# A change to a kernel

A Trainium2 kernel in raw Bass. Each change is traced through the code before it is run; then its result is given, and at the end why.

## The inputs

From the reference program:

~~~python
D_MODEL = 1024
BATCH = 1
SEQ = 256
DEPTH = 2
N_A = DEPTH // 2
N_B = DEPTH - N_A
N_DENSE = (DEPTH + 1) // 2
N_MOE = DEPTH // 2
HEAD_DIM = 128
N_HEADS_A = D_MODEL // HEAD_DIM
N_KV_HEADS_A = 2
GROUP_A = N_HEADS_A // N_KV_HEADS_A
N_IDX_HEADS = 8
IDX_DIM = 64
MAX_TOPK = 256
N_HEADS_B = D_MODEL // HEAD_DIM
ROPE_THETA = 500000.0
ROT_FRAC = 4
Q_BLOCK = 128
NORM_EPS = 1e-6
D_FF = 2816
N_EXPERTS = 8
TOP_K_EXPERTS = 2
A_Q = N_HEADS_A * HEAD_DIM
A_K = N_KV_HEADS_A * HEAD_DIM
A_V = N_KV_HEADS_A * HEAD_DIM
A_QI = N_IDX_HEADS * IDX_DIM
A_KI = IDX_DIM
A_WI = N_IDX_HEADS
A_IN = A_Q + A_K + A_V + A_QI + A_KI + A_WI
A_SPLITS = (A_Q, A_Q + A_K, A_Q + A_K + A_V, A_Q + A_K + A_V + A_QI, A_Q + A_K + A_V + A_QI + A_KI)
KV_B = 2 * N_HEADS_B * HEAD_DIM
kernel_name = "yoco_dsa_stickbreaking_moe_block"
_drawn_inputs = setup_inputs
def setup_inputs(seed: int = 0) -> dict:
    key = jax.random.key(seed)
    ks = iter(jax.random.split(key, 32))
    def w(shape, fan_in):
        return jax.random.normal(next(ks), shape, jnp.float32) * (fan_in ** -0.5)
    def gain(shape):
        return 1.0 + 0.02 * jax.random.normal(next(ks), shape, jnp.float32)
    return {
        "x": jax.random.normal(next(ks), (BATCH, SEQ, D_MODEL), jnp.float32),
        "a_norm_w": gain((N_A, D_MODEL)),
        "a_w_in": w((N_A, D_MODEL, A_IN), D_MODEL),
        "a_q_norm_w": gain((N_A, HEAD_DIM)),
        "a_k_norm_w": gain((N_A, HEAD_DIM)),
        "a_w_out": w((N_A, A_Q, D_MODEL), A_Q),
        "kv_norm_w": gain((D_MODEL,)),
        "kv_w": w((D_MODEL, KV_B), D_MODEL),
        "b_norm_w": gain((N_B, D_MODEL)),
        "b_w_q": w((N_B, D_MODEL, N_HEADS_B * HEAD_DIM), D_MODEL),
        "b_w_out": w((N_B, N_HEADS_B * HEAD_DIM, D_MODEL), N_HEADS_B * HEAD_DIM),
        "ffn_norm_w": gain((DEPTH, D_MODEL)),
        "dense_w_gate_up": w((N_DENSE, D_MODEL, 2 * D_FF), D_MODEL),
        "dense_w_down": w((N_DENSE, D_FF, D_MODEL), D_FF),
        "moe_router_w": w((N_MOE, D_MODEL, N_EXPERTS), D_MODEL),
        "moe_w_gate_up": w((N_MOE, N_EXPERTS, D_MODEL, 2 * D_FF), D_MODEL),
        "moe_w_down": w((N_MOE, N_EXPERTS, D_FF, D_MODEL), D_FF),
    }
def setup_inputs(seed=0):
    import zlib
    import numpy as np
    out = dict(_drawn_inputs(seed))
    spreads = {}
    factors = {'a_q_norm_w': 3.475, 'a_k_norm_w': 3.697, 'kv_norm_w': 2.736, 'b_norm_w': 3.362}
    for name, (base, spread) in spreads.items():
        noise = np.random.default_rng([zlib.crc32(name.encode()), seed]).standard_normal(out[name].shape)
        drawn = base * np.exp(spread * noise) if base else spread * noise
        out[name] = __import__('jax').numpy.asarray(drawn.astype(out[name].dtype))
    for name, factor in factors.items():
        out[name] = (out[name] * factor).astype(out[name].dtype)
    return out
~~~

## The kernel

This version passes the check below. Parts that the changes do not touch are left out, as marked.

~~~python
import concourse.bass as bass
from concourse import mybir
from concourse.alu_op_type import AluOpType as ALU
from contextlib import ExitStack
P = 128
TOK = 256
NT = TOK // P
DM = 1024
KD = DM // P
HD = 128
NH = 8
NKV = 2
# ... lines 13 to 19 left out
STEPS = F // FSTEP
NEXP = 8
SLOTS = 96
CHUNKS = -(-TOK // SLOTS)
JOBS = NEXP * CHUNKS
# ... lines 25 to 30 left out
NO_SLOT = -1.0e4
K_ID, K_BEFORE, K_AFTER, K_ONES, K_IMASK, K_SLOT, K_COS, K_SIN = 0, 128, 256, 384, 512, 768, 864, 896
K_EPS, K_ROW, K_TOKEN = 928, 929, 945
K_END = 947
NORM_A, NORM_F0, NORM_F1, NORM_KV, NORM_B = range(5)
T_IN, T_OUT, T_DENSE = 0, 5, 7
T_BQ, T_BK, T_BV, T_BO = T_DENSE + STEPS, T_DENSE + STEPS + 2, T_DENSE + STEPS + 4, T_DENSE + STEPS + 6
# ... lines 38 to 40 left out
def program(nc, x, a_norm_w, a_w_in, a_q_norm_w, a_k_norm_w, a_w_out, kv_norm_w, kv_w, b_norm_w,
# ... lines 42 to 45 left out
    AX = mybir.AxisListType
    ctx = ExitStack()
    with ctx:
        def sb(name, shape, dt=f32):
            return ctx.enter_context(nc.sbuf_tensor(name, shape, dt))
        def sem(name):
            return ctx.enter_context(nc.semaphore(name))
# ... lines 53 to 59 left out
        h = sb("h", [P, NT, DM])
        u = sb("u", [P, NT, DM])
        uT_hi = sb("uT_hi", [P, KD, TOK], f32r)
        uT_lo = sb("uT_lo", [P, KD, TOK], f32r)
# ... lines 64 to 71 stand in the diff
        nw = sb("nw", [P, 5 * KD])
        qk_w = sb("qk_w", [P, 2, HD])
        router = sb("router", [P, KD, NEXP])
        mean_sq = sb("mean_sq", [P, 4, NT, 2])
        rs = sb("rs", [P, 4, NT])
        one_out = sb("one_out", [1, 1])
# ... lines 78 to 81 left out
        rt = sb("rt", [P, 10, NT, NEXP])
        slot_of = sb("slot_of", [P, NT, JOBS + 1])
        gate_of = sb("gate_of", [P, NT, JOBS + 1])
        n_last_job = sb("n_last_job", [P, 1], i32)
# ... lines 86 to 91 left out
        ident, before, after = cst[:, K_ID:K_ID + P], cst[:, K_BEFORE:K_BEFORE + P], cst[:, K_AFTER:K_AFTER + P]
        ones, imask = cst[:, K_ONES:K_ONES + P], cst[:, K_IMASK:K_IMASK + 2 * P]
        eps = cst[:, K_EPS:K_EPS + 1]
        slot_no = cst[:, K_SLOT:K_SLOT + SLOTS]
# ... lines 96 to 119 left out
        bias = [take(128), take(256)]
# ... lines 121 to 132 left out
        d_raw = work[:, 1024:2048].rearrange("p (b f c) -> p b f c", b=2, f=2)
        d_hi = hid_hi[:, :].rearrange("p (f c) -> p f c", f=2)
        d_lo = hid_lo[:, :].rearrange("p (f c) -> p f c", f=2)
        m_hid = work[0:SLOTS, 0:1024].rearrange("p (b c) -> p b c", b=2)
# ... lines 137 to 143 stand in the diff
        m_u_lo = uT_lo[:, :, :].rearrange("p k t -> p (k t)")[:, 0:KD * SLOTS]
        m_hT_hi = hid_hi[:, 0:4 * SLOTS].rearrange("p (f c) -> p f c", f=4)
        m_hT_lo = hid_lo[:, 0:4 * SLOTS].rearrange("p (f c) -> p f c", f=4)
        y_first = u
        m_x = u[0:SLOTS, 0, :]
# ... lines 149 to 154 stand in the diff
        first_in = sem("first_in")
        up_in = [sem(f"up_in{s}") for s in range(RING)]
# ... lines 157 to 163 stand in the diff
        uT_ps, uT_h, uT_l = sem("uT_ps"), sem("uT_h"), sem("uT_l")
        proj_ps, proj_sb = sem("proj_ps"), sem("proj_sb")
# ... lines 166 to 172 left out
        res_ps = sem("res_ps")
        dve_chain = sem("dve_chain")
        silu_done, hid_raw, hid_h, hid_l = sem("silu_done"), sem("hid_raw"), sem("hid_h"), sem("hid_l")
        bk_sb, bq_sb = sem("bk_sb"), sem("bq_sb")
# ... lines 177 to 185 stand in the diff
        e_gather, e_u, e_u_h, e_u_l = sem("e_gather"), sem("e_u"), sem("e_u_h"), sem("e_u_l")
        e_scatter, e_added, out_done = sem("e_scatter"), sem("e_added"), sem("out_done")
# ... lines 188 to 192 left out
        u_ready, u_out, m_x_in, e_token_ps, e_token = (sem(n) for n in ("u_ready", "u_out", "m_x_in", "e_token_ps", "e_token"))
# ... lines 194 to 330 left out
        def _(pe):
            def uT_blocks(n):
                src = h if n in (0, 3) else u
                for t in range(NT):
                    if n == 0:
                        pe.wait_ge(x_in, 16 * NT)
                    elif n == 3:
                        pe.wait_ge(h_done, 11 + t)
                    else:
                        pe.wait_ge(u_done, NT * (n - 1) + t + 1)
                    for k in range(KD):
                        c = 256 * (k % 2) + P * t
                        mm = pe.transpose(bank[4 + k // 2][:, c:c + P], src[:, t, P * k:P * k + P], ident)
                        if t == NT - 1 and k % 2 == 1:
                            mm.then_inc(uT_ps, 1)
            def product(ps, a_hi, a_lo, b_hi, b_lo, start, stop, shared=False):
                pe.matmul(ps, a_hi, b_hi, start=start, stop=False, skip_group_check=shared)
                pe.matmul(ps, a_hi, b_lo, start=False, stop=False, skip_group_check=shared)
                return pe.matmul(ps, a_lo, b_hi, start=False, stop=stop, skip_group_check=shared)
            def token_columns(n, t, ps, cols=512):
                hi, lo = (buffer(b, n, 4 * cols).rearrange("p (k c) -> p k c", k=4) for b in (up_hi, up_lo))
                for j in range(4):
                    k = 4 * (n % 2) + j
# ... lines 354 to 362 stand in the diff
                        if t == 0 and n % 2 == 1:
                            mm.then_inc(res_ps, 1)
                    mm.then_inc(up_used, 1)
            pe.wait_ge(consts_in, 16)
            pe.wait_ge(rows_in, 16 * 4)
            pe.transpose(bank[0][:, 0:5 * KD], norm_rows[:, :], ident[0:5 * KD, 0:5 * KD]).then_inc(nw_ps, 1)
            uT_blocks(0)
            def project(j, halves=(0, 1)):
                cols = IN_COLS[j][1]
                for n in (2 * j + half for half in halves):
                    pe.wait_ge(up_l, n + 1)
                    if n < 2:
                        pe.wait_ge(uT_l, 2 * n + 2)
# ... lines 376 to 384 left out
                    mm.then_inc(up_used, 1)
# ... lines 386 to 516 left out
            def values(m):
# ... lines 518 to 525 left out
                mm.then_inc(up_used, 1)
# ... lines 527 to 538 left out
            values(3)
            sticks_after(3)
# ... lines 541 to 574 stand in the diff
                mm.then_inc(e_gather, 1)
            def tile_free(k, i):
# ... lines 577 to 582 left out
                elif tile >= 3 and tile % 2 == 1:
                    pe.wait_ge(e_silu, k * GROUPS + (seen + tile // 2))
                elif tile >= 4:
# ... lines 586 to 592 stand in the diff
                hi, lo = (buffer(b, p, 2048).rearrange("p (k c) -> p k c", k=4) for b in (up_hi, up_lo))
                for j in range(4):
                    c = slice(SLOTS * (4 * p + j), SLOTS * (4 * p + j + 1))
                    mm = product(bank[tile_bank[i % STEPS % 3]][0:SLOTS, :], m_u_hi[:, c], m_u_lo[:, c],
                                 hi[:, j, :], lo[:, j, :], p == 0 and j == 0, p == 1 and j == 3)
                mm.then_inc(up_used, 1)
# ... lines 599 to 606 left out
            def expert_dn(k, i):
                for f in range(2):
# ... lines 609 to 611 left out
                    if i % STEPS == 0 and f == 0:
                        pe.wait_ge(e_y_act, k + (i // STEPS + 1))
                        pe.wait_ge(e_y_dve, k + (i // STEPS + 1))
# ... lines 615 to 621 left out
            def iteration(k, i, last=False):
# ... lines 623 to 629 left out
                if i == 6 and last:
                    pe.wait_ge(e_pick, k + 1)
                    pe.wait_ge(e_u, k + 1)
# ... lines 633 to 637 left out
                if i == 5 and not last:
                    pe.wait_ge(e_u, k + 1)
                    slot_tokens(k + 1)
                if i >= DN_LATE and (i - DN_LATE < STEPS or not last):
                    expert_dn(k, i - DN_LATE)
# ... lines 643 to 650 stand in the diff
                job(k)
            pe.wait_ge(jobs_known, 1)
            last_job = pe.value_load(n_last_job[0:1, 0:1], min_val=NEXP - 1, max_val=JOBS - 1)
# ... lines 654 to 658 left out
            for half in range(2):
                pe.wait_ge((e_y_act, e_y_dve)[half], last_job + 2)
                c = slice(512 * half, 512 * half + 512)
                pe.matmul(pair[2][:, c], m_pickT[:, 0:P], m_y[:, c], start=True, stop=True).then_inc(e_scatter, 1)
            for half in range(2):
                c = slice(512 * half, 512 * half + 512)
                pe.matmul(pair[0][:, c], m_pickT[:, P:TOK], m_y[:, c], start=True, stop=True).then_inc(e_scatter, 1)
        @block.scalar
        def _(act):
            for r, w in ((NORM_A, a_norm_w), (NORM_F0, ffn_norm_w), (NORM_KV, kv_norm_w.unsqueeze(0))):
                n = KD * w.shape[0]
                act.dma_start(norm_rows[KD * r:KD * r + n, :], w.rearrange("l (k c) -> (l k) c", c=P)).then_inc(rows_in, 16)
            act.dma_start(qk_w[:, 0, :], a_q_norm_w[0].partition_broadcast(P)).then_inc(qkw_in, 16)
            act.dma_start(qk_w[:, 1, :], a_k_norm_w[0].partition_broadcast(P)).then_inc(qkw_in, 16)
            act.dma_start(router[:, :, :], moe_router_w[0].rearrange("(k p) e -> p k e", p=P)).then_inc(router_in, 16)
            def copy(out_, in_, scale=1.0):
                return act.activation(out_, in_, ACT.Copy, scale=scale)
            def up_piece(n):
# ... lines 677 to 680 left out
                if n >= 2:
                    act.wait_ge(up_used, n - 1)
                cols = piece_cols(n)
                copy(buffer(up_hi, n, 4 * cols), raw_piece(n, cols)).then_inc(up_h, 1)
            def dn_piece(n):
                if n % 2 == 0:
                    act.wait_ge(dn_in[(n // 2) % RING], dn_arrived(n // 2))
# ... lines 688 to 705 stand in the diff
                for t in range(NT):
                    act.wait_ge(ms_done, NT * n + t + 1)
                    act.activation(rs[:, n, t:t + 1], rs[:, n, t:t + 1], ACT.Sqrt).then_inc(root_done, 1)
            def uT_part(ready, norm):
                for b in range(4):
                    act.wait_ge(uT_ps, ready + b + 1)
                    for k in (2 * b, 2 * b + 1):
                        c = 256 * (k % 2)
                        e = copy(uT_hi[:, k, :], bank[4 + b][:, c:c + TOK], nw[:, KD * norm + k:KD * norm + k + 1])
                    e.then_inc(uT_h, 1)
            def output_part(n, ps):
                act.wait_ge(o_ps, n + 1)
                copy(uT_hi[:, 4 * (n % 2):4 * (n % 2) + 4, :], pair[ps][:, :].rearrange("p (i t) -> p i t", i=4)).then_inc(o_h, 1)
# ... lines 719 to 737 left out
            def qk_root_mean(g):
                act.wait_ge(proj_sb, (6, 8, 10)[g])
                for m, (t, i, v) in enumerate(heads(g)):
                    e = act.activation(sq[:, HD * m:HD * m + HD], v, ACT.Square, scale=HD ** -0.5,
                                       accum_out=qk_rs[:, g, t, i:i + 1])
# ... lines 743 to 770 left out
            for n in range(2):
                copy(qiT[:, 2 * n:2 * n + 2, :], bank[4 + n].rearrange("p (j t) -> p j t", j=2)).then_inc(idx_T_sb, 1)
            copy(kiT, bank[6][:, 0:TOK]).then_inc(idx_T_sb, 1)
# ... lines 774 to 781 left out
            qk_root_mean(1)
# ... lines 783 to 790 stand in the diff
                copy(dst, ps.rearrange("p (i t) -> p i t", i=2)).then_inc(qk_T_sb, 1)
# ... lines 792 to 800 left out
            for g in range(3):
                act.wait_ge(probT_ps, g + 1)
                if g == 0:
                    copy(probT[:, :, 0:P], pair[0][:, :].rearrange("p (i s) -> p i s", i=8)).then_inc(probT_sb, 1)
                else:
                    copy(probT[:, 4 * (g - 1):4 * g, P:], pair[g][:, :].rearrange("p (i s) -> p i s", i=4)).then_inc(probT_sb, 1)
# ... lines 807 to 814 left out
            for i in range(STEPS):
# ... lines 816 to 821 left out
                gate = pair[i % 2][:, :].rearrange("p (f c) -> p f c", f=2)[:, :, 0:TOK]
# ... lines 823 to 860 left out
            def values_copy(half):
                for t in range(NT):
                    if t == 0:
                        act.wait_ge(v_ps, half + 1)
                    else:
                        act.wait_ge(up_used, 2 * (T_BV + half + 1))
                    copy(v_b[:, t, 512 * half:512 * half + 512], bank[6 + t]).then_inc(v_sb, 1)
# ... lines 868 to 883 left out
            up_piece(2 * T_BO + 2)
            up_piece(2 * T_BO + 3)
            def up_half(k, i, p):
                if p == 0:
# ... lines 888 to 902 stand in the diff
                act.wait_ge(up_used, job_piece(T_MOE, 0, 0, k))
                copy(m_u_hi, m_u).then_inc(e_u_h, 1)
            def dn_step(k, i):
                for p in range(2):
# ... lines 907 to 909 left out
                    copy(buffer(dn_hi, p, DM), ffn_dn((STEPS + i % STEPS) % RING)[:, p, :]).then_inc(dn_h, 1)
            def silu_step(k, g):
                act.wait_ge(up_used, job_piece(T_MOE, STEPS * (g // GROUPS) + 2 * (g % GROUPS), 2, k))
# ... lines 913 to 915 left out
            def hidden_step(k, g):
                act.wait_ge(e_hT, k * GROUPS + (g + 1))
                n = hidden_blocks(g)
                copy(m_hT_hi[:, 0:n, :], bank[6][:, 0:n * SLOTS].rearrange("p (f c) -> p f c", f=n)).then_inc(e_hT_h, 1)
            def result(k):
                act.wait_ge(dn_used, job_piece(STEPS, STEPS, 0, k))
                act.wait_ge(y_saved, k + 1)
                copy(m_y[:, 0:512], bank[2][0:SLOTS, :]).then_inc(e_y_act, 1)
            def iteration(k, i, last=False):
# ... lines 925 to 939 left out
                if i == 7 and last:
                    act.wait_ge(e_pickT, 1)
                    copy(m_pickT, bank[5][0:SLOTS, 0:TOK]).then_inc(e_pickT_sb, 1)
            def job(k, last=False):
# ... lines 944 to 950 stand in the diff
                job(k)
            act.wait_ge(jobs_known, 1)
            last_job = act.value_load(n_last_job[0:1, 0:1], min_val=NEXP - 1, max_val=JOBS - 1)
# ... lines 954 to 958 left out
        def _(pool):
# ... lines 960 to 971 left out
            pool.memset(m_y, 0.0).then_inc(y_zero, 1)
            pool.wait_ge(y_zero, 1)
            pool.dma_start(y_rows[(NEXP - 1) * SLOTS:, :].rearrange("(j s) c -> s j c", s=SLOTS),
                           m_y.unsqueeze(1).to_broadcast([SLOTS, JOBS - NEXP + 1, DM])).then_inc(y_cleared, 16)
# ... lines 976 to 993 left out
            for t in range(NT):
                pool.wait_ge(u_ready, t + 1)
                pool.dma_start(u_rows[P * t:P * t + P, :], u[:, t, :]).then_inc(u_out, 16)
# ... lines 997 to 1004 stand in the diff
            then_next(pool.tensor_tensor(row, rank, expert_row, ALU.add))
            for c in range(1, CHUNKS):
                then_next(pool.tensor_scalar(spare, rank, SLOTS * c - NO_SLOT, float((NEXP - 1) * SLOTS), ALU.is_ge, ALU.mult))
                then_next(pool.tensor_tensor(row, row, spare, ALU.add))
# ... lines 1009 to 1022 left out
            then_next(pool.tensor_tensor(second_row, second_row, first_row, ALU.add))
            then_next(pool.tensor_scalar(rows_i[:, 0, :].unsqueeze(2), first_row, NO_SLOT, None, ALU.add))
            then_next(pool.tensor_scalar(rows_i[:, 1, :].unsqueeze(2), second_row, NO_SLOT, None, ALU.add))
# ... lines 1026 to 1032 stand in the diff
                pool.wait_ge(e_y_dve, k + 2)
                pool.dma_start(y_rows[bass.ds(k * SLOTS, SLOTS), :], m_y).then_inc(y_out, 16)
# ... lines 1035 to 1044 left out
            pool.wait_ge(e_gather, last_job + 1)
# ... lines 1046 to 1056 left out
        def _(dve):
            marks = [0]
            def mark(ins):
                marks[0] += 1
                ins.then_inc(dve_chain, 1)
                return marks[0]
            def reads(n):
                dve.wait_ge(dve_chain, n)
            def rstd(n, t):
                dve.wait_ge(sumsq, 4 * n + NT + t + 1)
                dve.scalar_tensor_tensor(rs[:, n, t:t + 1], mean_sq[:, n, t, 0:1], EPS, mean_sq[:, n, t, 1:2], ALU.add, ALU.add)\
                   .then_inc(ms_done, 1)
                dve.wait_ge(root_done, NT * n + t + 1)
                return dve.reciprocal(rs[:, n, t:t + 1], rs[:, n, t:t + 1])
            def normalise(n):
                for t in range(NT):
                    reads(mark(rstd(n, t)))
                    dve.tensor_scalar(u[:, t, :], h[:, t, :], rs[:, n, t:t + 1], None, ALU.mult).then_inc(u_done, 1)
            def up_piece(n):
                cols = piece_cols(n)
                dve.wait_ge(up_h, n + 1)
                dve.tensor_tensor(buffer(up_lo, n, 4 * cols), raw_piece(n, cols), buffer(up_hi, n, 4 * cols).bitcast(f32),
                                  ALU.subtract).then_inc(up_l, 1)
            def dn_piece(n):
                dve.wait_ge(dn_h, n + 1)
                dve.tensor_tensor(buffer(dn_lo, n, DM), ffn_dn((n // 2) % RING)[:, n % 2, :],
                                  buffer(dn_hi, n, DM).bitcast(f32), ALU.subtract).then_inc(dn_l, 1)
            def uT_part(m, norm):
                for b in range(4):
                    dve.wait_ge(uT_h, 4 * m + b + 1)
                    for k in (2 * b, 2 * b + 1):
                        c = 256 * (k % 2)
                        last = dve.scalar_tensor_tensor(uT_lo[:, k, :], bank[4 + b][:, c:c + TOK],
                                                        nw[:, KD * norm + k:KD * norm + k + 1],
                                                        uT_hi[:, k, :].bitcast(f32), ALU.mult, ALU.subtract)
                    last.then_inc(uT_l, 1)
            def output_part(n, ps):
                dve.wait_ge(o_h, n + 1)
# ... lines 1095 to 1109 stand in the diff
                c = cos[:, :, 0:16:step].unsqueeze(2).to_broadcast(shape)
                s = sin[:, :, 0:16:step].unsqueeze(2).to_broadcast(shape)
                tmp = rope_tmp
                t1, t2, t3, t4 = (tmp[:, 256 * j:256 * j + NT * n * half].rearrange("p (t n f) -> p t n f", t=NT, n=n)
# ... lines 1114 to 1122 left out
            dve.tensor_copy(nw[:, :], bank[0][:, 0:5 * KD]).then_inc(nw_done, 1)
# ... lines 1124 to 1127 left out
            for t in range(NT):
                rstd(0, t).then_inc(rs_done, 1)
# ... lines 1130 to 1186 left out
            for t in range(NT):
                reads(done[t])
                own = bias[t][:, P * t:P * t + P]
                done[t] = mark(dve.tensor_tensor(own, own, imask[:, P:2 * P], ALU.add))
            qk_rotate(1)
            qk_reciprocal(2)
# ... lines 1193 to 1201 stand in the diff
                prob, r, n, t = group(g)
                dve.wait_ge(logits_ps, g + 1)
                reads(done[t])
# ... lines 1205 to 1210 left out
                dve.tensor_reduce(soft[:, 0, r:r + n], prob, AX.X, ALU.max, negate=True).then_inc(rowmax_done, 1)
# ... lines 1212 to 1222 left out
            dve.wait_ge(h_done, 4)
# ... lines 1224 to 1263 left out
            def log_keep(j):
# ... lines 1265 to 1271 left out
                dve.scalar_tensor_tensor(lk[b], z, -SCALE, lb[b], ALU.mult, ALU.add).then_inc(keep_raw, 1)
            def exponent(j):
                dve.wait_ge(after_ps, j + 1)
                dve.tensor_tensor(neg[j % 2], both_banks(pair[2]), lb[j % 2], ALU.add).then_inc(expo_done, 1)
# ... lines 1276 to 1285 left out
            up_piece(n + 12)
            output_part(2, 0)
# ... lines 1288 to 1321 stand in the diff
            for t in range(NT):
                dve.tensor_tensor_scan(rank[:, t, :], ones[:, 0:NEXP], eq[:, t, :], 0.0, ALU.mult, ALU.add)
            reads(mark(dve.tensor_scalar(misc[:, :, 1:2], misc[:, :, 0:1], -1.0, 2.0, ALU.mult, ALU.add)))
# ... lines 1325 to 1338 stand in the diff
                for t in range(NT):
# ... lines 1340 to 1360 stand in the diff
                    .to_broadcast([P, 2, 4, SLOTS])
                src = pair[2][:, :].rearrange("p (b c) -> p b c", b=2)[:, :, 0:4 * SLOTS].rearrange("p b (j c) -> p b j c", j=4)
# ... lines 1363 to 1369 stand in the diff
                dve.scalar_tensor_tensor(h[:, t, :], rows[:, t, :], rows_f[:, which, t, 0:1], h[:, t, :], ALU.mult, ALU.add)
            def add_scattered(k, t):
                for half in range(2):
                    c = slice(512 * half, 512 * half + 512)
                    dve.wait_ge(e_scatter, 2 * t + half + 1)
                    dve.scalar_tensor_tensor(h[:, t, c], (pair[2], pair[0])[t][:, c], gate_of[:, t, bass.ds(k + 1, 1)], h[:, t, c],
                                             ALU.mult, ALU.add).then_inc(e_added, 1)
            def dn_step(k, i):
                for p in range(2):
                    dve.wait_ge(dn_h, job_piece(STEPS, i, p + 1, k))
                    dve.tensor_tensor(buffer(dn_lo, p, DM), ffn_dn((STEPS + i % STEPS) % RING)[:, p, :],
                                      buffer(dn_hi, p, DM).bitcast(f32), ALU.subtract).then_inc(dn_l, 1)
            def multiply_step(k, g):
# ... lines 1383 to 1385 left out
                if cols == 512:
                    dve.wait_ge(up_used, job_piece(T_MOE, tile + 1, 2, k))
# ... lines 1388 to 1392 left out
            def hidden_lo(k, g):
                dve.wait_ge(e_hT_h, k * GROUPS + (g + 1))
                n = hidden_blocks(g)
                dve.tensor_tensor(m_hT_lo[:, 0:n, :], bank[6][:, 0:n * SLOTS].rearrange("p (f c) -> p f c", f=n),
                                  m_hT_hi[:, 0:n, :].bitcast(f32), ALU.subtract).then_inc(e_hT_l, 1)
            def result(k):
                dve.wait_ge(dn_used, job_piece(STEPS, STEPS, 0, k))
                dve.wait_ge(y_saved, k + 1)
                dve.tensor_copy(m_y[:, 512:1024], bank[3][0:SLOTS, :]).then_inc(e_y_dve, 1)
            def iteration(k, i, last=False):
# ... lines 1403 to 1414 left out
                if i >= DN_LATE and (i - DN_LATE < STEPS or not last):
                    dn_step(k, i - DN_LATE)
# ... lines 1417 to 1423 stand in the diff
                if i == 9 and not last:
                    gathered(k + 1)
                if last and i in (7, 8):
                    add_saved(y_in_first, y_first, 4, i - 7)
                if last and i in (10, 11):
                    add_saved(y_in_second, y_second, 5, i - 10)
# ... lines 1430 to 1444 stand in the diff
                    job(k)
            job(last_job, last=True)
# ... lines 1447 to 1481 left out
~~~

## The check

Each version is built for the chip and then run in the instruction-level simulator with its race detector on. The run must end, and the outputs must be finite and agree with the reference within bounds. A version can fail by a data race, a semaphore race, a deadlock, NaN or inf, wrong values, a read of memory that it has not written, or a refusal by the build. The simulator fills memory that was never written with NaN and refuses most reads of bytes that still belong to an earlier tile. The race detector takes semaphore waits and drains, with what follows from them, as order. Queue order serves between TensorE's matmuls and transposes, except in the row-tile case below; on another engine it does not order a compute instruction's write after an earlier compute instruction's read, whatever the distance. It also counts as data races, when nothing orders them, two engines on one PSUM bank and 32-partition quadrant, reads included; two matmuls from different row tiles of one tiling mode into one bank and quadrant; and two Pool instructions in which different Q7 cores both read or both write the same 16 partitions, the cores being counted from each operand's start partition. A wait on an engine's compute instruction covers its earlier compute instructions. Most reads of SBUF or PSUM bytes last written under another tensor's name are refused, padding included.

## Change 1, to the kernel above

~~~diff
--- before.py
+++ after.py
@@ -64,8 +64,6 @@
         q_T = sb("q_T", [P, NH, TOK])
         hid_hi = sb("hid_hi", [P, 512], f32r)
         hid_lo = sb("hid_lo", [P, 512], f32r)
-        router_hi = sb("router_hi", [P, KD * NEXP], f32r)
-        router_lo = sb("router_lo", [P, KD * NEXP], f32r)
         work = sb("work", [P, 6 * 384])
         kT_a = sb("kT_a", [P, NKV, TOK])
         norm_rows = sb("norm_rows", [5 * KD, P])
@@ -137,7 +135,7 @@
         m_pick = work[:, 1536:1536 + NT * SLOTS].rearrange("p (t c) -> p t c", t=NT)
         m_pickT = work[0:SLOTS, 1792:1792 + TOK]
         q_flat = q_T[:, :, :].rearrange("p h t -> p (h t)")
-        route_T = work[0:NEXP, 0:TOK]
+        h_T = q_T
         m_y = q_flat[0:SLOTS, 0:DM]
         m_u = q_flat[:, DM:DM + KD * SLOTS]
         m_u_hi = uT_hi[:, :, :].rearrange("p k t -> p (k t)")[:, 0:KD * SLOTS]
@@ -149,6 +147,7 @@
         y_second = up_ring[:, (T_MOE + 7) % RING, 0:NT * DM].rearrange("p (t c) -> p t c", t=NT)
         pair = [ctx.enter_context(nc.psum_tensor(f"pair{i}", [P, 1024], f32)) for i in range(4)]
         tile_bank = (0, 1, 7)
+        gather_bank = (4, 5, 7, 3)
         bank = [pair[i // 2][:, 512 * (i % 2):512 * (i % 2) + 512] for i in range(8)]
         consts_in, x_in, rows_in, qkw_in, router_in = (sem(n) for n in
             ("consts_in", "x_in", "rows_in", "qkw_in", "router_in"))
@@ -157,7 +156,7 @@
         dn_in = [sem(f"dn_in{s}") for s in range(RING)]
         up_h, up_l, up_used = sem("up_h"), sem("up_l"), sem("up_used")
         dn_h, dn_l, dn_used = sem("dn_h"), sem("dn_l"), sem("dn_used")
-        router_h, router_l = sem("router_h"), sem("router_l")
+        router_l = sem("router_l")
         nw_ps, nw_done = sem("nw_ps"), sem("nw_done")
         h_done = sem("h_done")
         sumsq, ms_done, root_done, rs_done, u_done = (sem(n) for n in ("sumsq", "ms_done", "root_done", "rs_done", "u_done"))
@@ -177,9 +176,10 @@
         z_ps, z_log, keep_raw, keep_done = sem("z_ps"), sem("z_log"), sem("keep_raw"), sem("keep_done")
         after_ps, expo_done, stick_raw, stick_done = sem("after_ps"), sem("expo_done"), sem("stick_raw"), sem("stick_done")
         v_ps, v_sb = sem("v_ps"), sem("v_sb")
-        routeT_ps, routeT_sb = sem("routeT_ps"), sem("routeT_sb")
+        hT_ps, hT_act, hT_dve = sem("hT_ps"), sem("hT_act"), sem("hT_dve")
         route_ps, route_top, route_exp, sel_done = sem("route_ps"), sem("route_top"), sem("route_exp"), sem("sel_done")
         rank_ps, jobs_known = sem("rank_ps"), sem("jobs_known")
+        first_gather, first_u_h, first_u_l = sem("first_gather"), sem("first_u_h"), sem("first_u_l")
         e_silu, e_raw, e_hT, e_hT_h, e_hT_l = sem("e_silu"), sem("e_raw"), sem("e_hT"), sem("e_hT_h"), sem("e_hT_l")
         e_y_act, e_y_dve = sem("e_y_act"), sem("e_y_dve")
         e_pick, e_pickT, e_pickT_sb = sem("e_pick"), sem("e_pickT"), sem("e_pickT_sb")
@@ -354,9 +354,11 @@
                     mm = product(ps[:, 0:cols], uT_hi[:, k, P * t:P * t + P], uT_lo[:, k, P * t:P * t + P],
                                  hi[:, j, :], lo[:, j, :], k == 0, k == KD - 1)
                 return mm
-            def residual_product(n0, first_bank):
+            def residual_product(n0, first_bank, before_last=None):
                 for n in range(2 * n0, 2 * n0 + 4):
                     half = n // 2 - n0
+                    if n == 2 * n0 + 3 and before_last is not None:
+                        before_last()
                     pe.wait_ge(up_l, n + 1)
                     for t in range(NT):
                         mm = token_columns(n, t, bank[first_bank + 2 * t + half])
@@ -541,34 +543,53 @@
             pe.wait_ge(v_sb, 4)
             weighted_values(att, lambda t, i: v_b[:, t, HD * i:HD * i + HD], (0, 1), stick_done)
             pe.wait_ge(o_l, 4)
-            residual_product(T_BO, 0)
-            uT_blocks(3)
-            pe.wait_ge(uT_l, 20)
+            def stream_T(half, t):
+                pe.wait_ge(h_done, 8 + 2 * half + t + 1)
+                for j in range(4):
+                    c = 512 * half + P * j
+                    mm = pe.transpose(bank[4 + 2 * half + t][:, P * j:P * j + P], h[:, t, c:c + P], ident)
+                mm.then_inc(hT_ps, 1)
+            def router_product(half, t):
+                pe.wait_ge((hT_act, hT_dve)[t], half + 1)
+                for k in range(4 * half, 4 * half + 4):
+                    mm = pe.matmul(bank[2 * t][:, 0:NEXP], h_T[:, k, P * t:P * t + P], router[:, k, :],
+                                   start=(k == 0), stop=(k == KD - 1))
+                return mm
+            def first_half_T():
+                stream_T(0, 0)
+                stream_T(0, 1)
+            residual_product(T_BO, 0, first_half_T)
             pe.wait_ge(router_l, 1)
-            for k in range(KD):
-                c = slice(NEXP * k, NEXP * k + NEXP)
-                mm = product(bank[0][0:NEXP, 0:TOK], router_hi[:, c], router_lo[:, c], uT_hi[:, k, :], uT_lo[:, k, :],
-                             k == 0, k == KD - 1)
-            mm.then_inc(routeT_ps, 1)
-            pe.wait_ge(routeT_sb, 1)
-            for t in range(NT):
-                mm = pe.transpose(bank[1][:, NEXP * t:NEXP * t + NEXP], route_T[:, P * t:P * t + P], ident[0:NEXP, 0:NEXP])
-            mm.then_inc(route_ps, 1)
+            stream_T(1, 0)
+            router_product(0, 0)
+            router_product(0, 1)
+            stream_T(1, 1)
+            router_product(1, 0).then_inc(route_ps, 1)
+            router_product(1, 1).then_inc(route_ps, 1)
             pe.wait_ge(sel_done, 1)
             routed = rt[:, 5]
-            pe.matmul(bank[0][:, 0:8], before, routed[:, 0, :], start=True, stop=True)
-            pe.matmul(bank[0][:, 8:16], ones, routed[:, 0, :], start=True, stop=False)
-            pe.matmul(bank[0][:, 8:16], before, routed[:, 1, :], start=False, stop=True)
-            pe.matmul(bank[0][:, 16:24], ones, routed[:, 0, :], start=True, stop=False)
-            pe.matmul(bank[0][:, 16:24], ones, routed[:, 1, :], start=False, stop=True).then_inc(rank_ps, 1)
+            pe.matmul(bank[6][:, 0:8], before, routed[:, 0, :], start=True, stop=True)
+            pe.matmul(bank[6][:, 8:16], ones, routed[:, 0, :], start=True, stop=False)
+            pe.matmul(bank[6][:, 8:16], before, routed[:, 1, :], start=False, stop=True)
+            pe.matmul(bank[6][:, 16:24], ones, routed[:, 0, :], start=True, stop=False)
+            pe.matmul(bank[6][:, 16:24], ones, routed[:, 1, :], start=False, stop=True).then_inc(rank_ps, 1)
             def slot_tokens(j):
                 pe.wait_ge(e_pick, j + 1)
                 for t in range(NT):
                     mm = pe.matmul(bank[4][0:SLOTS, 0:1], m_pick[:, t, :], cst[:, K_TOKEN + t:K_TOKEN + t + 1],
                                    start=(t == 0), stop=(t == NT - 1))
                 mm.then_inc(e_token_ps, 1)
+            def gather_first():
+                pe.wait_ge(e_pick, 1)
+                for k in range(KD):
+                    c = SLOTS * (k % 2)
+                    for t in range(NT):
+                        mm = pe.matmul(bank[gather_bank[k // 2]][:, c:c + SLOTS], h[:, t, P * k:P * k + P], m_pick[:, t, :],
+                                       start=(t == 0), stop=(t == NT - 1))
+                    if k % 2 == 1:
+                        mm.then_inc(first_gather if k < KD - 1 else e_gather, 1)
             def gather(j):
-                pe.wait_ge(m_x_in, 16 * j + 16)
+                pe.wait_ge(m_x_in, 16 * j)
                 for b in range(KD):
                     c = SLOTS * (b % 4)
                     mm = pe.transpose(bank[4 + b // 4][:, c:c + SLOTS], m_x[:, P * b:P * b + P], ident[0:SLOTS, 0:SLOTS])
@@ -586,7 +607,9 @@
                     pe.wait_ge(e_raw, k * GROUPS + (seen + tile // 2 - 1))
             def expert_up(k, i, p):
                 pe.wait_ge(up_l, job_piece(T_MOE, i, p + 1, k))
-                if i % STEPS == 0 and p == 0:
+                if i == 0:
+                    pe.wait_ge((first_u_l, e_u_l)[p], 1)
+                elif i % STEPS == 0 and p == 0:
                     pe.wait_ge(e_u_l, k + (i // STEPS + 1))
                 if i >= 3 and p == 0:
                     tile_free(k, i)
@@ -643,8 +666,7 @@
             def job(k, last=False):
                 for i in range(FIRST, STEPS + FIRST):
                     iteration(k, i, last)
-            slot_tokens(0)
-            gather(0)
+            gather_first()
             for i in range(FIRST):
                 iteration(0, i)
             with pe.Fori(0, NEXP - 1) as k:
@@ -688,18 +710,20 @@
                 if n >= 2:
                     act.wait_ge(dn_used, n - 1)
                 copy(buffer(dn_hi, n, DM), ffn_dn((n // 2) % RING)[:, n % 2, :]).then_inc(dn_h, 1)
+            def squares_half(n, half):
+                for t in range(NT):
+                    if n == 0:
+                        act.wait_ge(x_in, 16 * NT)
+                    else:
+                        act.wait_ge(h_done, 4 * (n - 1) + NT * half + t + 1)
+                    c = slice(512 * half, 512 * half + 512)
+                    act.activation(u[:, t, c], h[:, t, c], ACT.Square, scale=DM ** -0.5,
+                                   accum_out=mean_sq[:, n, t, half:half + 1]).then_inc(sumsq, 1)
             def squares(n):
                 if n > 0:
                     act.activation(one_out[:, :], ones[0:1, 0:1], ACT.Sqrt)
                 for half in range(2):
-                    for t in range(NT):
-                        if n == 0:
-                            act.wait_ge(x_in, 16 * NT)
-                        else:
-                            act.wait_ge(h_done, 4 * (n - 1) + NT * half + t + 1)
-                        c = slice(512 * half, 512 * half + 512)
-                        act.activation(u[:, t, c], h[:, t, c], ACT.Square, scale=DM ** -0.5,
-                                       accum_out=mean_sq[:, n, t, half:half + 1]).then_inc(sumsq, 1)
+                    squares_half(n, half)
                 if n > 0:
                     roots(n)
             def roots(n):
@@ -783,8 +807,6 @@
             qk_scale(1)
             proj_copy(4)
             qk_root_mean(2)
-            act.wait_ge(router_in, 16)
-            copy(router_hi[:, :], router[:, :, :].rearrange("p k e -> p (k e)")).then_inc(router_h, 1)
             for n, ps in enumerate((bank[4], bank[5], bank[6], bank[7], bank[0])):
                 act.wait_ge(qk_T, n + 1)
                 dst = kT_a[:, :, :] if n == 0 else q_T[:, 2 * (n - 1):2 * n, :]
@@ -888,15 +910,28 @@
                     act.wait_ge(up_in[(T_MOE + i % STEPS) % RING], job_up_arrived(i % STEPS, k + i // STEPS))
                 act.wait_ge(up_used, job_piece(T_MOE, i, p - 1, k))
                 copy(buffer(up_hi, p, 2048), raw_piece(2 * (T_MOE + i % STEPS) + p)).then_inc(up_h, 1)
-            uT_part(12, NORM_F1)
-            squares(3)
-            act.wait_ge(routeT_ps, 1)
-            copy(route_T, bank[0][0:NEXP, 0:TOK]).then_inc(routeT_sb, 1)
+            def stream_T(half):
+                act.wait_ge(hT_ps, 2 * half + 1)
+                copy(h_T[:, 4 * half:4 * half + 4, 0:P], bank[4 + 2 * half].rearrange("p (j c) -> p j c", j=4)).then_inc(hT_act, 1)
             up_half(0, 0, 0)
+            act.activation(one_out[:, :], ones[0:1, 0:1], ACT.Sqrt)
+            stream_T(0)
+            squares_half(3, 0)
+            stream_T(1)
             up_half(0, 0, 1)
+            squares_half(3, 1)
+            roots(3)
+            for k in range(KD):
+                if k % 2 == 0:
+                    act.wait_ge(*((first_gather, k // 2 + 1) if k < KD - 2 else (e_gather, 1)))
+                c = slice(SLOTS * k, SLOTS * k + SLOTS)
+                e = copy(m_u_hi[:, c], bank[gather_bank[k // 2]][:, SLOTS * (k % 2):SLOTS * (k % 2) + SLOTS],
+                         nw[:, KD * NORM_F1 + k:KD * NORM_F1 + k + 1])
+                if k % 2 == 1:
+                    e.then_inc(first_u_h, 1)
             act.wait_ge(route_top, 1)
             for t in range(NT):
-                e = act.activation(rt[:, 6, t, :], rt[:, 0, t, :], ACT.Exp, bias=rt[:, 9, t, 2:3])
+                e = act.activation(rt[:, 6, t, :], rt[:, 0, t, :], ACT.Exp, bias=rt[:, 9, t, 2:3], scale=rs[:, 3, t:t + 1])
             e.then_inc(route_exp, 1)
             def gathered(k):
                 act.wait_ge(e_u, k + 1)
@@ -944,7 +979,6 @@
                 act.activation(one_out[:, :], ones[0:1, 0:1], ACT.Silu)
                 for i in range(FIRST, STEPS + FIRST):
                     iteration(k, i, last)
-            gathered(0)
             for i in range(1, FIRST):
                 iteration(0, i)
             with act.Fori(0, NEXP - 1) as k:
@@ -997,8 +1031,6 @@
             def fetch(j):
                 pool.indirect_dma_start(m_x, None, u_rows, bass.IndirectOffsetOnAxis(slot_token[:, 0:1], 0)).then_inc(m_x_in, 16)
             pool.wait_ge(u_out, 16 * NT)
-            pool.wait_ge(e_token, 1)
-            fetch(0)
             pool.wait_ge(jobs_known, 1)
             rank, routed, gate, misc = rt[:, 3], rt[:, 5], rt[:, 7], rt[:, 9]
             row, second, first_row, second_row, gate1, gate2, kept, spare = (rows_f[:, j] for j in range(8))
@@ -1026,7 +1058,7 @@
             def save(k):
                 pool.wait_ge(y_saved, k + 1)
                 pool.wait_ge(e_gather, k + 1)
-                pool.wait_ge(e_token, k + 2)
+                pool.wait_ge(e_token, k + 1)
                 pool.tensor_tensor(tick, tick, tick, ALU.mult).then_inc(tick_done, 1)
                 fetch(k + 1)
                 pool.wait_ge(e_y_act, k + 2)
@@ -1095,15 +1127,17 @@
                 c = slice(4 * (n % 2), 4 * (n % 2) + 4)
                 dve.tensor_tensor(uT_lo[:, c, :], pair[ps][:, :].rearrange("p (i t) -> p i t", i=4),
                                   uT_hi[:, c, :].bitcast(f32), ALU.subtract).then_inc(o_l, 1)
+            def add_half(first_bank, tile0, res0, half):
+                for t in range(NT):
+                    if t == 0:
+                        dve.wait_ge(res_ps, res0 + half + 1)
+                    else:
+                        dve.wait_ge(up_used, 2 * (tile0 + half + 1))
+                    c = slice(512 * half, 512 * half + 512)
+                    dve.tensor_tensor(h[:, t, c], h[:, t, c], bank[first_bank + 2 * t + half], ALU.add).then_inc(h_done, 1)
             def add_residual(first_bank, tile0, res0):
                 for half in range(2):
-                    for t in range(NT):
-                        if t == 0:
-                            dve.wait_ge(res_ps, res0 + half + 1)
-                        else:
-                            dve.wait_ge(up_used, 2 * (tile0 + half + 1))
-                        c = slice(512 * half, 512 * half + 512)
-                        dve.tensor_tensor(h[:, t, c], h[:, t, c], bank[first_bank + 2 * t + half], ALU.add).then_inc(h_done, 1)
+                    add_half(first_bank, tile0, res0, half)
             def rope(v, half, step):
                 n = v.shape[2]
                 shape = [P, NT, n, half]
@@ -1193,9 +1227,10 @@
             qk_rotate(2)
             up_piece(10)
             up_piece(11)
-            dve.wait_ge(router_h, 1)
-            dve.tensor_tensor(router_lo[:, :], router[:, :, :].rearrange("p k e -> p (k e)"),
-                              router_hi[:, :].bitcast(f32), ALU.subtract).then_inc(router_l, 1)
+            dve.wait_ge(router_in, 16)
+            dve.tensor_tensor(router[:, :, :], router[:, :, :],
+                              nw[:, KD * NORM_F1:KD * NORM_F1 + KD].unsqueeze(2).to_broadcast([P, KD, NEXP]),
+                              ALU.mult).then_inc(router_l, 1)
             def group(g):
                 return (prob0, 0, 8, 0) if g == 0 else (prob1[:, 4 * (g - 1):4 * g, :], 4 + 4 * g, 4, 1)
             for g in range(3):
@@ -1288,34 +1323,33 @@
             output_part(3, 1)
             up_piece(n + 13)
             up_piece(2 * T_BO + 2)
+            add_half(0, T_BO, 2, 0)
             up_piece(2 * T_BO + 3)
-            add_residual(0, T_BO, 2)
             def up_half(k, i, p):
                 dve.wait_ge(up_h, job_piece(T_MOE, i, p + 1, k))
                 dve.tensor_tensor(buffer(up_lo, p, 2048), raw_piece(2 * (T_MOE + i % STEPS) + p),
                                   buffer(up_hi, p, 2048).bitcast(f32), ALU.subtract).then_inc(up_l, 1)
-            dve.memset(m_y[:, 0:512], 0.0).then_inc(e_y_act, 1)
-            dve.memset(m_y[:, 512:1024], 0.0).then_inc(e_y_dve, 1)
-            dve.memset(slot_of[:, :, JOBS:JOBS + 1], NO_SLOT)
-            dve.memset(gate_of[:, :, 0:1], 0.0)
-            uT_part(4, NORM_F1)
+            def stream_T(half):
+                dve.wait_ge(hT_ps, 2 * half + 2)
+                dve.tensor_copy(h_T[:, 4 * half:4 * half + 4, P:TOK], bank[5 + 2 * half].rearrange("p (j c) -> p j c", j=4))\
+                   .then_inc(hT_dve, 1)
+            dve.memset(slot_of[:, :, JOBS:JOBS + 1], NO_SLOT).then_inc(e_y_act, 1)
+            dve.memset(gate_of[:, :, 0:1], 0.0).then_inc(e_y_dve, 1)
+            stream_T(0)
+            up_half(0, 0, 0)
+            add_half(0, T_BO, 2, 1)
+            stream_T(1)
             lg, gt, eq, rank, fits, routed, ex, gate = (rt[:, j] for j in range(8))
             misc = rt[:, 9]
             wide = [P, NT, NEXP]
             for t in range(NT):
-                last = rstd(3, t)
-            reads(mark(last))
-            for t in range(NT):
-                dve.tensor_scalar(u[:, t, :], h[:, t, :], rs[:, 3, t:t + 1], None, ALU.mult).then_inc(u_ready, 1)
-            dve.wait_ge(route_ps, 1)
-            for t in range(NT):
-                last = dve.tensor_scalar(lg[:, t, :], bank[1][:, NEXP * t:NEXP * t + NEXP], rs[:, 3, t:t + 1], None, ALU.mult)
+                dve.wait_ge(route_ps, t + 1)
+                last = dve.tensor_copy(lg[:, t, :], bank[2 * t][:, 0:NEXP])
             reads(mark(last))
             for t in range(NT):
                 last = dve.max(top8[:, t, :], lg[:, t, :])
             reads(mark(last))
             first, second = top8[:, :, 0:1], top8[:, :, 1:2]
-            dve.tensor_scalar(misc[:, :, 2:3], first, -1.0, None, ALU.mult).then_inc(route_top, 1)
             dve.tensor_tensor(misc[:, :, 0:1], first, second, ALU.is_gt)
             dve.tensor_tensor(gt, lg, second.to_broadcast(wide), ALU.is_gt)
             reads(mark(dve.tensor_tensor(eq, lg, second.to_broadcast(wide), ALU.is_equal)))
@@ -1325,14 +1359,12 @@
             reads(mark(dve.tensor_tensor(fits, rank, misc[:, :, 1:2].to_broadcast(wide), ALU.is_le)))
             reads(mark(dve.tensor_tensor(fits, fits, eq, ALU.mult)))
             dve.tensor_tensor(routed, fits, gt, ALU.add).then_inc(sel_done, 1)
+            for t in range(NT):
+                last = rstd(3, t)
+            reads(mark(last))
             dve.wait_ge(sel_done, 1)
-            dve.wait_ge(route_exp, 1)
-            reads(mark(dve.tensor_tensor(ex, ex, routed, ALU.mult)))
-            reads(mark(dve.tensor_reduce(misc[:, :, 3:4], ex, AX.X, ALU.add)))
-            reads(mark(dve.reciprocal(misc[:, :, 4:5], misc[:, :, 3:4])))
-            reads(mark(dve.tensor_tensor(gate, ex, misc[:, :, 4:5].to_broadcast(wide), ALU.mult)))
             dve.wait_ge(rank_ps, 1)
-            ranks = bank[0][:, 0:NT * NEXP].rearrange("p (t e) -> p t e", t=NT)
+            ranks = bank[6][:, 0:NT * NEXP].rearrange("p (t e) -> p t e", t=NT)
             reads(mark(dve.tensor_scalar(rank, ranks, -NO_SLOT, None, ALU.add)))
             reads(mark(dve.tensor_tensor(rank, rank, routed, ALU.mult)))
             def pick(j):
@@ -1340,21 +1372,45 @@
                     last = dve.tensor_scalar(m_pick[:, t, :], slot_no, slot_of[:, t, bass.ds(j, 1)], None, ALU.is_equal)
                 last.then_inc(e_pick, 1)
             def tokens_known(j):
-                dve.wait_ge(e_token_ps, j + 1)
+                dve.wait_ge(e_token_ps, j)
                 dve.tensor_copy(slot_token[:, 0:1], bank[4][0:SLOTS, 0:1]).then_inc(e_token, 1)
             slots = [dve.tensor_scalar(slot_of[:, :, NEXP * c:NEXP * (c + 1)], rank, NO_SLOT - SLOTS * c, None, ALU.add)
                      for c in range(CHUNKS)]
             reads(mark(slots[-1]))
-            pick(0)
-            for c in range(CHUNKS):
-                dve.tensor_copy(gate_of[:, :, 1 + NEXP * c:1 + NEXP * (c + 1)], gate)
-            tokens_known(0)
-            reads(mark(dve.tensor_reduce(misc[:, 0, 5:6], bank[0][:, 2 * NEXP:3 * NEXP], AX.X, ALU.max)))
+            for t in range(NT):
+                last = dve.tensor_scalar(m_pick[:, t, :], slot_no, slot_of[:, t, 0:1], rs[:, 3, t:t + 1],
+                                         ALU.is_equal, ALU.mult)
+            last.then_inc(e_pick, 1)
+            for t in range(NT):
+                last = dve.tensor_scalar(misc[:, t, 2:3], first[:, t, :], rs[:, 3, t:t + 1], -1.0, ALU.mult, ALU.mult)
+            last.then_inc(route_top, 1)
+            for k in range(KD):
+                if k % 2 == 0:
+                    dve.wait_ge(first_u_h, k // 2 + 1)
+                c = slice(SLOTS * k, SLOTS * k + SLOTS)
+                last = dve.scalar_tensor_tensor(m_u_lo[:, c], bank[gather_bank[k // 2]][:, SLOTS * (k % 2):SLOTS * (k % 2) + SLOTS],
+                                                nw[:, KD * NORM_F1 + k:KD * NORM_F1 + k + 1], m_u_hi[:, c].bitcast(f32),
+                                                ALU.mult, ALU.subtract)
+                if k % 4 == 3:
+                    last.then_inc((first_u_l, e_u_l)[k // 4], 1)
+            up_half(0, 0, 1)
+            for t in range(NT):
+                dve.tensor_scalar(u[:, t, :], h[:, t, :], rs[:, 3, t:t + 1], None, ALU.mult).then_inc(u_ready, 1)
+            dve.wait_ge(e_u_l, 1)
+            reads(mark(dve.tensor_reduce(misc[:, 0, 5:6], bank[6][:, 2 * NEXP:3 * NEXP], AX.X, ALU.max)))
             reads(mark(dve.tensor_scalar(misc[:, 0, 6:7], misc[:, 0, 5:6], float(SLOTS), float(JOBS - NEXP),
                                          ALU.is_gt, ALU.mult)))
             for t in range(NT):
                 dve.tensor_tensor_scan(rows_f[:, 1, t, :], ones[:, 0:NEXP], routed[:, t, :], 0.0, ALU.mult, ALU.add)
-            dve.tensor_scalar(n_last_job[:, :], misc[:, 0, 6:7], float(NEXP - 1), None, ALU.add).then_inc(jobs_known, 1)
+            dve.tensor_scalar(n_last_job[:, :], misc[:, 0, 6:7], float(NEXP - 1), None, ALU.add).then_inc(e_u, 1)
+            dve.wait_ge(route_exp, 1)
+            reads(mark(dve.tensor_tensor(ex, ex, routed, ALU.mult)))
+            reads(mark(dve.tensor_reduce(misc[:, :, 3:4], ex, AX.X, ALU.add)))
+            reads(mark(dve.reciprocal(misc[:, :, 4:5], misc[:, :, 3:4])))
+            reads(mark(dve.tensor_tensor(gate, ex, misc[:, :, 4:5].to_broadcast(wide), ALU.mult)))
+            for c in range(CHUNKS):
+                last = dve.tensor_copy(gate_of[:, :, 1 + NEXP * c:1 + NEXP * (c + 1)], gate)
+            last.then_inc(jobs_known, 1)
             def gathered(k):
                 dve.wait_ge(e_gather, k + 1)
                 w = nw[:, KD * NORM_F1:KD * (NORM_F1 + 1)].rearrange("p (b j) -> p b j", b=2).unsqueeze(3)\
@@ -1363,7 +1419,7 @@
                 dve.tensor_tensor(m_u.rearrange("p (b j c) -> p b j c", b=2, j=4), src, w, ALU.mult).then_inc(e_u, 1)
             def gathered_lo(k):
                 dve.wait_ge(e_u, k + 1)
-                dve.wait_ge(e_u_h, k + 1)
+                dve.wait_ge(e_u_h, k)
                 dve.tensor_tensor(m_u_lo, m_u, m_u_hi.bitcast(f32), ALU.subtract).then_inc(e_u_l, 1)
             def add_saved(rows_in, rows, which, t):
                 dve.wait_ge(rows_in[t], 16)
@@ -1417,7 +1473,7 @@
                 if g is not None and (g < GROUPS or not last):
                     hidden_lo(k, g)
                 if i == 4 and not last:
-                    dve.wait_ge(e_token_ps, k + 1)
+                    dve.wait_ge(e_gather, k + 1)
                     pick(k + 1)
                 if i == 6 and not last:
                     tokens_known(k + 1)
@@ -1430,15 +1486,11 @@
             def job(k, last=False):
                 for i in range(FIRST, STEPS + FIRST):
                     iteration(k, i, last)
-            dve.wait_ge(jobs_known, 1)
-            up_half(0, 0, 0)
-            up_half(0, 0, 1)
-            gathered(0)
-            gathered_lo(0)
             for i in range(1, FIRST):
                 iteration(0, i)
             with dve.Fori(0, NEXP - 1) as k:
                 job(k)
+            dve.wait_ge(jobs_known, 1)
             last_job = dve.value_load(n_last_job[0:1, 0:1], min_val=NEXP - 1, max_val=JOBS - 1)
             with dve.If(last_job > NEXP - 1):
                 with dve.Fori(NEXP - 1, JOBS - 1) as k:
~~~

### Trace

1. The hunks in order:
- `router_hi`/`router_lo` removed.
- `h_T = q_T` replaces `route_T`; `gather_bank = (4, 5, 7, 3)` is new.
- Semaphores: `router_h`, `routeT_*` leave; `hT_ps/act/dve`, `first_gather/u_h/u_l` arrive.
- PE: `before_last` hook, `stream_T` (banks 4-7), `router_product` (banks 0, 2), ranks in bank 6, `gather_first`; `gather` waits `16 * j`; `expert_up` waits `first_u_l`/`e_u_l`.
- ACT: `squares_half`, `stream_T`, direct `m_u_hi` copies, exp with `scale=rs`; `gathered(0)` gone.
- Pool: `fetch(0)` gone, `e_token` wait becomes k+1.
- DVE: router scaled in place, `add_half`, logits copied raw, scaled first pick, direct `m_u_lo`, later gates and `jobs_known`, shifted counts.

2. Router scaling. DVE waits `router_in` 16 and multiplies by `nw` columns 16..23 (NORM_F1 = 2). PE waits `router_l`. `nw[:, 8n+k]` belongs to feature 128k+p, as does `router[p, k, e]`. Logits are h·(w·R) without rs. A positive rs per token keeps the top two; exp uses rs·lg + (−rs·first), the normalised exponent. The algebra closes.

3. Could the hook deadlock? Before piece 2T_BO+3, PE waits `h_done` 9 and 10. DVE `add_half(...,0)` needs `res_ps` 3 and `up_used` 2(T_BO+1), both from pieces 2T_BO and 2T_BO+1. DVE issues it after `up_piece(2 * T_BO + 2)` and before `up_piece(2 * T_BO + 3)`, so neither side blocks the other. ACT `up_half(0,0,0)` needs the buffer's previous piece, 2T_BO+2, used; that piece precedes the hook. ACT then waits `hT_ps` 1. DVE waits `hT_ps` 2, then `up_h`, then `res_ps` 4. PE next waits `h_done` 11, `hT_act` 1, `hT_dve` 1, `h_done` 12, `hT_act` 2 and `hT_dve` 2. ACT's second copy needs only `hT_ps` 3, DVE's needs 4. No cycle.

4. Do the banks collide? `stream_T` writes bank 4+2·half+t: 4, 5, 6, 7. ACT reads 4 and 6 after counts 1 and 3; DVE reads 5 and 7 after 2 and 4. The residual uses 0 and 2 for half 0, 1 and 3 for half 1. Logits enter 0 and 2 only after `h_done` 9 and 10, when DVE has read them. `route_ps` 1 lets DVE read bank 0 while PE writes only bank 2. The bank 0 accumulation is split by transposes in bank 6 or 7 and a group in bank 2; the Trainium skill's PSUM page confines a `first_mm` clear to its own bank and quadrants, so the partial sum survives.

5. Ranks in bank 6: PE waited `hT_act` 2 before its last logits, so ACT's read is over. DVE reads bank 6 again for the maximum, late, after `e_u_l`. The hidden transposes into bank 6 need DVE's multiplied hidden values, which DVE issues after that maximum. Their exact wait line is left out; their data come from there.

6. `gather_first`: two blocks per bank, columns 0 and 96, each a closed group with t=0 start. `first_gather` rises at k=1, 3, 5; `e_gather` at k=7. ACT waits 1, 2, 3, then `e_gather` 1, and raises `first_u_h` after each bank's second block. DVE reads the bank only after that count, so ACT and DVE never share one. Banks 4, 5 and 7 were emptied before logits finished; bank 3 was read by DVE before `e_pick`. Pick is slot==slot_no times rs, so the product is u transposed, and `nw` scales it: right values, shape [128, 96] per block.

7. `expert_up(0,0,0)` waits `first_u_l` 1, raised at k=3, and reads blocks 0..3; p=1 waits `e_u_l` 1, raised at k=7. Tile 0 writes bank 0, outside the gather banks. Tile 2 writes bank 7 after `e_u_l` 1. Down products enter banks 2 and 3 later still. For i=STEPS the older branch waits `e_u_l` k+2. These close.

8. Shifted counts, with k=0, 3, 6. `slot_tokens(k+1)` brings `e_token_ps` to 1, 4, 7; `tokens_known(k+1)` waits k+1. `e_token` reaches k+1, Pool's wait. `fetch(k+1)` brings `m_x_in` to 16(k+1), PE's wait `16 * j`. `e_gather` becomes k+2 and `gathered(k+1)` waits k+2. `e_u` starts at 1 on `n_last_job`, then k+2. ACT's `e_u_h` is k+1 after `gathered(k+1)`, and `gathered_lo(k+1)` waits k+1. All agree.

9. Is `m_pick` overwritten early? At i=4 DVE waits `e_gather` k+1: for k=0 that is `gather_first` itself; for k≥1 `gather(k)` follows `slot_tokens(k)` on PE. The rs-scaled pick serves only job 0; the last job is at least 7, so scatter uses a plain pick.

10. `h_T` bytes: ACT and DVE fill t=0 and t=1 columns for each half, all before the products. `m_y` and `m_u` alias it. `m_u` is next written in `gathered(1)`, `m_y` by `result`, both after PE progress. Dropping the `m_y` memsets: is zero ever read? `save(k)` waits `e_y_*` k+2, after `result(k)` writes all 96×1024. The two surviving small memsets supply the initial 1. Pool's clearing DMA also reads `m_y`; its completion wait is not printed, and no printed line shows it still open here.

11. Same-engine order. `rs` is read after `reads(mark(last))`; `slot_of` after its mark. ACT's exp waits `route_top`, a later DVE instruction than lg, rs and misc. `sumsq` goes 13..16, and `rstd` waits 15 and 16, so ACT's scratch writes to u precede DVE's u. Pool's `u_ready` comes before `jobs_known`, whose path through `route_exp` needs ACT, which needs `e_gather`, which needs `e_pick`: acyclic. `jobs_known` follows `n_last_job`, so every `value_load` is covered.

12. Operands: DVE and ACT read a single PSUM source each; PE takes fp32 by fp32; scalar pointers are [P,1]. Two router buffers leave, so space shrinks. Semaphores grow by three.

13. No step led to a failure. The riskiest new access is ACT and DVE sharing gather banks and rewriting `m_u_hi`/`m_u_lo`; `dve.wait_ge(first_u_h, k // 2 + 1)` closes it. The residue is the unprinted wait for Pool's clearing DMA on the `q_T` bytes. The forecast is that it passes.

Verdict before the run: it passes the check (chance of passing: 82 in 100).

### Result

The version passed the check. It also gave the right result on a Trainium2 chip.

## Why change 1 passed

A near version failed with a data race:

~~~text
PsumBankConflict: PSUM bank conflict (core 0): Activation READ(pair2) and the earlier PE WRITE(pair2) both use PSUM bank 4, partitions 0-31, and nothing orders them: the earlier instruction is PE instruction #2484 and engine Activation is only synchronized with PE instructions through #2480.
Prior Instruction I-3759 :  PE Matmult out=[dt.float32@pair2_set+288:[[1024, 128], [1, 96]]] in=[dt.float32@work_set+1632:[[2304, 128], [1, 96]], dt.float32@h_set+1408:[[2048, 128], [1, 128]]] start_tensor_calc=False stop_tensor_calc=True tile_size=(128, 128) tile_position=(0, 0)  update:S[first_gather]++1
[cut]
~~~

From that version to this one (the hunks that bear on the fault; one other is left out):

~~~diff
--- before.py
+++ after.py
@@ -148,4 +148,5 @@
         pair = [ctx.enter_context(nc.psum_tensor(f"pair{i}", [P, 1024], f32)) for i in range(4)]
         tile_bank = (0, 1, 7)
+        gather_bank = (4, 5, 7, 3)
         bank = [pair[i // 2][:, 512 * (i % 2):512 * (i % 2) + 512] for i in range(8)]
         consts_in, x_in, rows_in, qkw_in, router_in = (sem(n) for n in
@@ -582,7 +583,7 @@
                 pe.wait_ge(e_pick, 1)
                 for k in range(KD):
-                    c = SLOTS * (k % 4)
+                    c = SLOTS * (k % 2)
                     for t in range(NT):
-                        mm = pe.matmul(bank[4 + k // 4][:, c:c + SLOTS], h[:, t, P * k:P * k + P], m_pick[:, t, :],
+                        mm = pe.matmul(bank[gather_bank[k // 2]][:, c:c + SLOTS], h[:, t, P * k:P * k + P], m_pick[:, t, :],
                                        start=(t == 0), stop=(t == NT - 1))
                     if k % 2 == 1:
@@ -925,5 +926,5 @@
                     act.wait_ge(*((first_gather, k // 2 + 1) if k < KD - 2 else (e_gather, 1)))
                 c = slice(SLOTS * k, SLOTS * k + SLOTS)
-                e = copy(m_u_hi[:, c], bank[4 + k // 4][:, SLOTS * (k % 4):SLOTS * (k % 4) + SLOTS],
+                e = copy(m_u_hi[:, c], bank[gather_bank[k // 2]][:, SLOTS * (k % 2):SLOTS * (k % 2) + SLOTS],
                          nw[:, KD * NORM_F1 + k:KD * NORM_F1 + k + 1])
                 if k % 2 == 1:
@@ -1388,5 +1389,5 @@
                     dve.wait_ge(first_u_h, k // 2 + 1)
                 c = slice(SLOTS * k, SLOTS * k + SLOTS)
-                last = dve.scalar_tensor_tensor(m_u_lo[:, c], bank[4 + k // 4][:, SLOTS * (k % 4):SLOTS * (k % 4) + SLOTS],
+                last = dve.scalar_tensor_tensor(m_u_lo[:, c], bank[gather_bank[k // 2]][:, SLOTS * (k % 2):SLOTS * (k % 2) + SLOTS],
                                                 nw[:, KD * NORM_F1 + k:KD * NORM_F1 + k + 1], m_u_hi[:, c].bitcast(f32),
                                                 ALU.mult, ALU.subtract)
~~~

The place most likely to break is `gather_first`, where PE fills PSUM block by block while ACT and DVE drain it. The deciding rule is in the checker's statement and the Trainium skill's PSUM page: two engines may not be unordered on one bank and quadrant, even at disjoint columns.

ACT starts reading at `first_gather` 1, raised by block k=1. In this version `bank[gather_bank[k // 2]]` gives each bank two blocks (columns 0 and 96), so that count means PE has finished with bank 4 and has moved to 5, then 7, then 3. DVE reads a bank only after `first_u_h`, raised by ACT's second copy from it.

The near version used `bank[4 + k // 4]` with `SLOTS * (k % 4)`, four blocks per bank. The message names the PE write at `pair2_set+288`: 288 = 96 × 3, so k=3, input offset 1408 = 1024 + 384, the t=1 product. ACT was synchronised through #2480, four matmuls before #2484, which is the last product of k=1. Its read of bank 4 was therefore unordered against k=2 and k=3. The counts allowed ACT in after two blocks while the bank was complete only after four. The PSUM page says such overlap raises a collision error on trn2; the near version on a chip is not run.

The trace in hindsight. The forecast was right. Step 6 decided it: two blocks per bank, with `first_gather` raised at k=1, 3 and 5 and `e_gather` at k=7. It closed ACT against DVE in words, but never said outright that PE has left the bank ACT reads. Step 13 then named the ACT and DVE sharing as riskiest and credited `first_u_h`, whereas the reported pair was PE against ACT, which the bank split separates.

Step 4 is false in "split by transposes in bank 6 or 7": between the two halves of the bank 0 sum the only transposes are those of `stream_T(1, 1)`, in bank 7; those in bank 6 come before the sum starts. The group in bank 2 does stand between them, and the conclusion holds. Step 10's "all before the products" is too strong: the products of half 0 wait only for `hT_act` 1 and `hT_dve` 1, so the columns of half 1 may be filled after them. Each product still waits for the columns that it reads.

Step 3's buffer reuse, step 5's hidden-transpose wait and step 10's clearing DMA rested on left-out lines. The pass settles the doubt about the clearing DMA for the simulated run.

To carry over. When consumers start draining PSUM before the producer has finished all its blocks, check that each count that admits a reader also marks the producer's last write to that whole bank and quadrant, not just to the columns being read, or that the producer waits for that reader before it writes the bank and quadrant again.
